# A change to a kernel

A Trainium2 kernel in raw Bass. Each change is traced through the code before it is run; then its result is given, and at the end why.

## The inputs

From the reference program:

~~~python
D_MODEL = 1024
BATCH = 1
SEQ = 512
DEPTH = 2
CHUNK = 64
LEFT_CHUNKS = 8
BAND = LEFT_CHUNKS + 1
N_HEADS = 16
HEAD_DIM = D_MODEL // N_HEADS
D_ATT = N_HEADS * HEAD_DIM
REL_CLIP = 128
N_REL = 2 * REL_CLIP + 1
D_RNN = ((4 * D_MODEL // 3 + 127) // 128) * 128
RNN_BLOCKS = 16
RNN_BLOCK_DIM = D_RNN // RNN_BLOCKS
CONV_WIDTH = 4
LRU_C = 8.0
D_FF = ((8 * D_MODEL // 3 + 127) // 128) * 128
EPS = 1e-6
IN_SPLITS = (D_RNN, 2 * D_RNN, 2 * D_RNN + D_ATT, 2 * D_RNN + 2 * D_ATT,
             2 * D_RNN + 3 * D_ATT, 2 * D_RNN + 3 * D_ATT + D_MODEL)
D_IN = 2 * D_RNN + 3 * D_ATT + 2 * D_MODEL
kernel_name = "hybrid_rglru_chunkattn_macaron"
_drawn_inputs = setup_inputs
def setup_inputs(seed: int = 0) -> dict:
    key = jax.random.key(seed)
    ks = jax.random.split(key, 32)
    nrm = lambda k, shape, scale: jax.random.normal(k, shape, jnp.float32) * scale
    gain = lambda k, shape: 1.0 + 0.02 * jax.random.normal(k, shape, jnp.float32)
    u = jax.random.uniform(ks[9], (DEPTH, D_RNN), jnp.float32, minval=0.9, maxval=0.999)
    a0 = u ** (1.0 / LRU_C)
    return {
        "x": nrm(ks[0], (BATCH, SEQ, D_MODEL), 1.0),
        "norm_ffn1": gain(ks[1], (DEPTH, D_MODEL)),
        "ffn1_w_gate": nrm(ks[2], (DEPTH, D_MODEL, D_FF), D_MODEL ** -0.5),
        "ffn1_w_up": nrm(ks[3], (DEPTH, D_MODEL, D_FF), D_MODEL ** -0.5),
        "ffn1_w_down": nrm(ks[4], (DEPTH, D_FF, D_MODEL), D_FF ** -0.5),
        "norm_mix": gain(ks[5], (DEPTH, D_MODEL)),
        "w_in": nrm(ks[6], (DEPTH, D_MODEL, D_IN), D_MODEL ** -0.5),
        "gate_bias": nrm(ks[7], (DEPTH, 2 * D_MODEL), 0.01),
        "conv_w": nrm(ks[8], (DEPTH, CONV_WIDTH, D_RNN), CONV_WIDTH ** -0.5),
        "conv_b": nrm(ks[10], (DEPTH, D_RNN), 0.01),
        "rg_w_a": nrm(ks[11], (DEPTH, RNN_BLOCKS, RNN_BLOCK_DIM, RNN_BLOCK_DIM), RNN_BLOCK_DIM ** -0.5),
        "rg_b_a": nrm(ks[12], (DEPTH, D_RNN), 0.01),
        "rg_w_x": nrm(ks[13], (DEPTH, RNN_BLOCKS, RNN_BLOCK_DIM, RNN_BLOCK_DIM), RNN_BLOCK_DIM ** -0.5),
        "rg_b_x": nrm(ks[14], (DEPTH, D_RNN), 0.01),
        "rg_lambda": jnp.log(a0) - jnp.log1p(-a0),
        "w_up_a": nrm(ks[15], (DEPTH, D_RNN, D_MODEL), D_RNN ** -0.5),
        "q_gain": gain(ks[16], (DEPTH, HEAD_DIM)),
        "k_gain": gain(ks[17], (DEPTH, HEAD_DIM)),
        "rel_table": nrm(ks[18], (DEPTH, N_HEADS, N_REL), 0.1),
        "w_up_b": nrm(ks[19], (DEPTH, D_ATT, D_MODEL), D_ATT ** -0.5),
        "w_out": nrm(ks[20], (DEPTH, D_MODEL, D_MODEL), D_MODEL ** -0.5),
        "norm_ffn2": gain(ks[21], (DEPTH, D_MODEL)),
        "ffn2_w_gate": nrm(ks[22], (DEPTH, D_MODEL, D_FF), D_MODEL ** -0.5),
        "ffn2_w_up": nrm(ks[23], (DEPTH, D_MODEL, D_FF), D_MODEL ** -0.5),
        "ffn2_w_down": nrm(ks[24], (DEPTH, D_FF, D_MODEL), D_FF ** -0.5),
    }
def setup_inputs(seed=0):
    import zlib
    import numpy as np
    out = dict(_drawn_inputs(seed))
    spreads = {}
    factors = {'norm_ffn1': 4.392,
     'norm_mix': 5.79,
     'gate_bias': 8.0,
     'rg_b_a': 23.293,
     'rg_b_x': 8.0,
     'q_gain': 8.0,
     'k_gain': 8.0,
     'rel_table': 7.362,
     'norm_ffn2': 4.984,
     'conv_b': 3.129}
    for name, (base, spread) in spreads.items():
        noise = np.random.default_rng([zlib.crc32(name.encode()), seed]).standard_normal(out[name].shape)
        drawn = base * np.exp(spread * noise) if base else spread * noise
        out[name] = __import__('jax').numpy.asarray(drawn.astype(out[name].dtype))
    for name, factor in factors.items():
        out[name] = (out[name] * factor).astype(out[name].dtype)
    return out
~~~

## The kernel

This version passes the check below. Parts that the changes do not touch are left out, as marked.

~~~python
from contextlib import ExitStack
import numpy as np
import concourse.bass as bass
from concourse import mybir
F32, F32R = mybir.dt.float32, mybir.dt.float32r
ACT, ALU = mybir.ActivationFunctionType, mybir.AluOpType
P = 128
D, S, DEPTH = 1024, 512, 2
HEADS, HD, CHUNK = 16, 64, 64
REL_CLIP, CONV, LRU_C, EPS = 128, 4, 8.0, 1e-6
RNN = ((4 * D // 3 + P - 1) // P) * P
RB = RNN // 16
FF = ((8 * D // 3 + P - 1) // P) * P
KD, KR, KF, KS = D // P, RNN // P, FF // P, S // P
PAIR = 2 * P
TURNS = FF // PAIR
SLOTS, AHEAD = 4, 3
IDLE_TURNS = (16, 4)
CW = 4 * PAIR
# ... lines 20 to 40 stand in the diff
G11B = [(0, 3), (3, 6), (6, 9), (9, 11)]
UP_A = [G11A, G11A, G11B, G11B]
XR_CHUNKS = (KR // 2) * len(G8) + 1
FFN_CHUNKS = TURNS * 4 + (KD // 2) * len(G22)
MIX_CHUNKS = 2 * XR_CHUNKS + RG_CHUNKS + sum(map(len, UP_A)) + 2 * KD + 2 * KD + KD + KD + KD
CHUNKS = 2 * FFN_CHUNKS + MIX_CHUNKS
BEFORE_ATTENTION = FFN_CHUNKS + MIX_CHUNKS - 3 * KD
PAR, NPAR = {}, 0
for _name, _n in (("ffn1_next", KD), ("mix", KD), ("ffn2", KD), ("gate", 2 * KD), ("conv_w", CONV * KR),
                  ("conv_b", KR), ("b_a", KR), ("b_x", KR), ("lam", KR), ("q_gain", 1), ("k_gain", 1)):
# ... lines 51 to 58 left out
TURNED = [(0, KS * P, (0,)), (KS * P, KS * P, (1, 3)), (2 * KS * P, 2 * P, (2,))]
# ... lines 60 to 64 left out
PER_TURN = {"hi_made": 4, "lo_made": 4, "chunk_begun": 4, "for_dve": 4, "silu_made": 2, "to_split": 2,
            "split_hi": 2, "split_lo": 2,
# ... lines 67 to 75 left out
class Counts:
    def __init__(self, sems, starts):
        self.names = {id(s): n for n, s in sems.items()}
        self.all = {n: Count(starts.get(n, 0)) for n in sems}
        self.open = {}
    def step(self, sem, by=1):
        self.all[self.names[id(sem)]].n += by
    def made(self, sem, by=1):
        self.step(sem, by)
        return by
    def now(self, sem, back=0):
        self.step(sem, -back)
        v = self.all[self.names[id(sem)]].value()
        self.step(sem, back)
        return v
    def next(self, sem, by=1):
        self.step(sem, by)
        return self.now(sem)
    def enter(self, kind, table, reg, first=0):
        self.open[kind] = (table, first, {n: c.n for n, c in self.all.items()})
        for n, c in self.all.items():
            c.loops[kind] = (reg, table.get(n, 0))
            c.n -= first * table.get(n, 0)
    def leave(self, kind, passes):
        table, first, before = self.open.pop(kind)
        for n, c in self.all.items():
            per = table.get(n, 0)
            made = c.n + first * per - before[n]
            assert made in (0, per), (kind, n, made, per)
            c.n = before[n] + made * (passes - first)
            del c.loops[kind]
def trunk(nc, x_in, w_gate1, w_up1, w_down1, w_in, rg_band, w_up_a, w_up_b, w_out, w_gate2, w_up2, w_down2,
# ... lines 108 to 111 left out
    with ctx:
        def sb(name, shape, dt=F32):
            return ctx.enter_context(nc.sbuf_tensor(name, shape, dt))
        def views(*parts):
            made = []
            with ExitStack() as scope:
                for n, (name, shape, dt) in enumerate(parts):
                    made.append(scope.enter_context(nc.sbuf_tensor(name, shape, dt)))
            return made
        def sem(name):
            return ctx.enter_context(nc.semaphore(name))
# ... lines 123 to 134 left out
        h_hi, h_lo = views(("h_hi", [P, KD, S], F32R), ("h_lo", [P, KD, S], F32R))
        y_tok, = views(("y_tok", [P, KS, D], F32))
        sb("h_and_y_tok", [P, 2, KD, S])
        raw = sb("raw", [P, SLOTS, CW])
        whi, wlo = sb("whi", [P, SLOTS, CW], F32R), sb("wlo", [P, SLOTS, CW], F32R)
        tmp = sb("tmp", [P, 2, S])
        square = sb("square", [P, 2, S])
        rstd = square[:, 0, :]
        rstd_mix = sb("rstd_mix", [P, S])
        square_hi, square_lo = sb("square_hi", [P, 2, S], F32R), sb("square_lo", [P, 2, S], F32R)
        R = KR * S
        act_hi, act_lo, gate, _ = views(("act_hi", [P, KF, S], F32R), ("act_lo", [P, KF, S], F32R),
# ... lines 147 to 152 stand in the diff
        q, k, ya_out, gb_out, v, p0, p1, pt0, band2, pt1_tail = views(
            ("q", [P, KD, S], F32), ("k", [P, KD, S], F32), ("ya_out", [P, KD, S], F32), ("gb_out", [P, KD, S], F32),
            ("v", [P, KS, D], F32), ("p0", [P, TRI], F32), ("p1", [P, TRI], F32), ("pt0", [P, TRI], F32),
            ("band2", [P, S], F32), ("pt1_tail", [P, TRI - 2 * S], F32))
        o_hi, o_lo = views(("o_hi", [P, KD, S], F32R), ("o_lo", [P, KD, S], F32R))
        _, m_hi, m_lo = views(("pad_h", [P, 4 * N], F32), ("m_hi", [P, KD, S], F32R), ("m_lo", [P, KD, S], F32R))
        x_tok, _, rel_t = views(("x_tok", [P, KS, D], F32), ("pad_r", [P, 4 * N + KS * D + 3 * TRI - KS * D], F32),
                                ("rel_t", [DEPTH * HEADS, RELROW], F32))
        prob = [p0, p1]
        qk = [q, k]
        pt = [[pt0[:, at:at + width] for at, width, _ in TURNED],
              [square[:, 0, :], square[:, 1, :], pt1_tail[:, :]]]
        bias_of = [tmp[:, 0, :], tmp[:, 1, :], band2[:, :]]
        ps = ctx.enter_context(nc.psum_tensor("ps", [P, 8, S], F32))
        hi_made, lo_made, chunk_begun = sem("hi_made"), sem("lo_made"), sem("chunk_begun")
        raw_loaded = [sem(f"raw_loaded{s}") for s in range(SLOTS)]
        for_act, for_dve = sem("for_act"), sem("for_dve")
        bank_read = [sem(f"bank_read{b}") for b in range(8)]
        silu_made = sem("silu_made")
# ... lines 172 to 178 stand in the diff
        scan_step, soft_step = sem("scan_step"), sem("soft_step")
        lam_exp, decay_made = sem("lam_exp"), sem("decay_made")
        gelu_made, qk_made, qk_rstd = sem("gelu_made"), sem("qk_made"), sem("qk_rstd")
        scored, exp_made, inv_made = sem("scored"), sem("exp_made"), sem("inv_made")
        late_prob, early_prob = sem("late_prob"), sem("early_prob")
        turned, heads_out = [sem(f"turned{e}") for e in range(2)], sem("heads_out")
        gb_made, gb_act, ga_act = sem("gb_made"), sem("gb_act"), sem("ga_act")
        col_turned, xr_scaled = sem("col_turned"), sem("xr_scaled")
        band_masked = sem("band_masked")
        band_loaded = [sem(f"band_loaded{n}") for n in range(BANDS_HELD)]
        par_loaded = sem("par_loaded")
# ... lines 190 to 196 stand in the diff
            "diff_made": diff_made, "drive_made": drive_made, "scan_step": scan_step, "soft_step": soft_step,
            "lam_exp": lam_exp, "decay_made": decay_made, "gelu_made": gelu_made, "qk_made": qk_made,
            "qk_rstd": qk_rstd, "scored": scored, "exp_made": exp_made, "inv_made": inv_made,
            "late_prob": late_prob, "early_prob": early_prob, "heads_out": heads_out,
            "gb_made": gb_made, "gb_act": gb_act, "ga_act": ga_act, "col_turned": col_turned, "xr_scaled": xr_scaled,
            "band_masked": band_masked, "par_loaded": par_loaded,
            **{f"turned{e}": turned[e] for e in range(2)},
            **{f"bank_read{b}": bank_read[b] for b in range(8)},
            **{f"raw_loaded{s}": raw_loaded[s] for s in range(SLOTS)},
            **{f"band_loaded{n}": band_loaded[n] for n in range(BANDS_HELD)}}
        par_free, gain_loaded = sem("par_free"), sem("gain_loaded")
        x_loaded = [sem(f"x_loaded{n}") for n in range(2 * KS)]
        rel_loaded, rel_padded, rel_stored, consts_made = (
            sem("rel_loaded"), sem("rel_padded"), sem("rel_stored"), sem("consts_made"))
        out_made, out_stored = [sem(f"out_made{h}") for h in range(2)], sem("out_stored")
        end_turned = [sem(f"end_turned{h}") for h in range(2)]
# ... lines 213 to 220 left out
        def mix_bank(n):
            return 2 + n % 6
        XR_T, RG_T, YR_T, G_T, UA_T, QK_T = np.cumsum([0, KR, 2 * KR, KR, KD, KD]).tolist()
        V_BANKS = [4, 5, 2, 3, 6, 4, 5, 7]
        UB_T, OUT_T = 0, KD
        TURN_BANK, OUT_BANK, GB_BANK = ((4, 5), (1, 3), (4, 5)), 6, 7
        def score_at(t, e, i):
            b = {3: 2 * e + 1, 2: 2 * e, 1: TURN_BANK[2][e] if t else 2 * e + 1, 0: 2 * e}[i]
            at = 3 * P if i == 0 and t else 0
            return b, slice(at, at + (i + 1) * P)
        block = ctx.enter_context(nc.Block())
        @block.sync
        def _(sp):
            C = counts(lo_made=0)
            place = [0]
            def load(src, shape):
                s = place[0] % SLOTS
                place[0] += 1
                sp.wait_ge(lo_made, C.next(lo_made))
                n = int(np.prod(shape))
                dst = raw[:, s, 0:n].rearrange("p (a b) -> p a b", a=shape[0]) if len(shape) == 2 else raw[:, s, 0:n]
                sp.dma_start(dst, src).then_inc(raw_loaded[s], 16)
# ... lines 243 to 249 left out
            def ffn(w_gate, w_up, w_down, l, behind_first=None):
                g_, u_ = rows(w_gate, KD), rows(w_up, KD)
                if behind_first:
                    for w in (g_, u_):
                        for a, b in G8:
                            load(w[:, bass.ds(l * KD + a, 4), 0:PAIR], (4, PAIR))
                            if w is g_ and a == 0:
                                behind_first()
                first = 1 if behind_first else 0
                with sp.Fori(first, TURNS) as i:
                    C.enter("turn", PER_TURN, i, first)
                    for w in (g_, u_):
                        for a, b in G8:
# ... lines 263 to 268 stand in the diff
                    at = slice(part * D // 2, (part + 1) * D // 2)
                    for n in range(KS):
                        sp.dma_start(x_tok[:, n, at], x_t[:, n, at]).then_inc(x_loaded[part * KS + n], 16)
            for l in range(DEPTH):
                final = l == DEPTH - 1
                if l:
                    sp.wait_ge(par_free, l)
                    sp.dma_start(par[:, :].rearrange("p (a n) -> p a n", a=1),
                                 params.rearrange("l p n -> p l n")[:, bass.ds(l, 1), :]).then_inc(par_loaded, 16)
                ffn(w_gate1, w_up1, w_down1, l, None if l else x_in_tiles)
                win = rows(w_in, KD)
                for base, band in ((XR0, False), (0, True), (YR0, False)):
# ... lines 281 to 286 stand in the diff
                        pairs(w_in, KD, l, base, KR // 2, G8)
                        load(win[:, bass.ds(l * KD, KD), base + (KR - 1) * P:base + KR * P], (KD, P))
                pairs(w_in, KD, l, G0, KD // 2, G8)
                pairs(w_up_a, KR, l, 0, KD // 2, UP_A)
                pairs(w_in, KD, l, Q0, KD, G8)
                sp.wait_ge(band_masked, C.next(band_masked))
                sp.wait_ge(rel_stored, 32)
                def band_of(head):
                    n = head % BANDS_HELD
                    rows_ = rel_band[:, :, :].rearrange("h p n -> p h n")[:, bass.ds(l * HEADS + head, 1), :]
                    for p_, w_ in ((0, S - CHUNK), (CHUNK, S)):
                        sp.dma_start(bias_of[n][p_:p_ + CHUNK, 0:w_].rearrange("p (a n) -> p a n", a=1),
# ... lines 299 to 305 left out
                for t in range(KD + 1):
# ... lines 307 to 310 left out
                    if t >= 2:
                        sp.wait_ge(exp_made, C.next(exp_made, 2 * KS))
# ... lines 313 to 323 left out
            for c, (a, b) in enumerate(ENDS):
                for n in range(2):
                    sp.wait_ge(out_made[n], c + 1)
                    sp.dma_start(out_t[:, n * half:(n + 1) * half, a * P:b * P],
                                 y_tok[:, n * half:(n + 1) * half, a * P:b * P]).then_inc(out_stored, 16)
            sp.wait_ge(out_stored, 2 * len(ENDS) * 16)
        @block.gpsimd
        def _(pool):
# ... lines 332 to 335 left out
            nc.gpsimd.memset(ones[:, :].bitcast(F32), 1.0).then_inc(chunk_begun, AHEAD)
# ... lines 337 to 344 left out
            def lo(c, s):
                pool.wait_ge(hi_made, c + 1)
                nc.gpsimd.tensor_tensor(wlo[:, s, :], raw[:, s, :], whi[:, s, :].bitcast(F32), ALU.subtract
                                        ).then_inc(lo_made, 1)
            for c in range(AHEAD):
                lo(c, c)
            for l in range(DEPTH):
                final = l == DEPTH - 1
                with pool.Fori(0, BEFORE_ATTENTION // SLOTS - 1) as n:
                    for s in range(SLOTS):
                        lo(n * SLOTS + (l * CHUNKS + AHEAD + s), (AHEAD + s) % SLOTS)
                def ring(c):
                    lo(l * CHUNKS + BEFORE_ATTENTION + c, (BEFORE_ATTENTION + c) % SLOTS)
# ... lines 358 to 363 left out
                with pool.Fori(0, (CHUNKS - BEFORE_ATTENTION - KD) // SLOTS - final) as n:
                    for s in range(SLOTS):
                        lo(n * SLOTS + (l * CHUNKS + BEFORE_ATTENTION + KD + AHEAD + s), (AHEAD + s) % SLOTS)
                if final:
                    lo(DEPTH * CHUNKS - 1, SLOTS - 1)
        @block.scalar
        def _(act):
            C = counts()
            place = [0]
            def ring(n=1):
                for _ in range(n):
                    s = place[0] % SLOTS
                    place[0] += 1
                    act.wait_ge(chunk_begun, C.next(chunk_begun))
                    act.wait_ge(raw_loaded[s], C.next(raw_loaded[s], 16))
                    nc.scalar.activation(whi[:, s, :], raw[:, s, :], ACT.Copy).then_inc(hi_made, C.made(hi_made))
            def col(name, j=0):
                return par[:, PAR[name] + j:PAR[name] + j + 1]
            def read(b, dst, func, **how):
                act.wait_ge(for_act, C.next(for_act))
                nc.scalar.activation(dst, ps[:, b, :], func, **how).then_inc(bank_read[b], C.made(bank_read[b]))
            def hi_of(dst, src):
                act.wait_ge(to_split, C.next(to_split))
                nc.scalar.activation(dst, src, ACT.Copy).then_inc(split_hi, C.made(split_hi))
# ... lines 388 to 404 left out
            def high(t, src, gain):
                nc.scalar.activation(h_hi[:, t, :], src, ACT.Identity, scale=gain).then_inc(split_hi, C.made(split_hi))
# ... lines 407 to 411 left out
            def ffn(gains, ends=False, first=None, behind=None, ahead=2):
# ... lines 413 to 415 left out
                if first:
                    first()
# ... lines 418 to 447 left out
            for t in range(KD):
                act.wait_ge(for_act, C.next(for_act))
# ... lines 450 to 452 left out
            for t in range(KD):
                if t < KD // 2:
                    C.step(bank_read[t])
                else:
                    act.wait_ge(split_lo, t + 1)
# ... lines 458 to 470 left out
            for l in range(DEPTH):
# ... lines 472 to 480 left out
                def conv_init(t):
                    act.wait_ge(xr_scaled, C.next(xr_scaled))
                    nc.scalar.activation(u[:, t, :], ps[:, mix_bank(XR_T + t), :], ACT.Identity,
                                         scale=col("conv_w", (CONV - 1) * KR + t), bias=col("conv_b", t)
                                         ).then_inc(conv_begun, C.made(conv_begun))
                def conv_hi(t):
                    C.step(bank_read[mix_bank(XR_T + t)])
                    act.wait_ge(bank_read[mix_bank(XR_T + t)], C.now(bank_read[mix_bank(XR_T + t)]))
                    nc.scalar.activation(u_hi[:, t, :], u[:, t, :], ACT.Copy).then_inc(split_hi, C.made(split_hi))
# ... lines 490 to 506 left out
                for m in range(KR):
                    for g in range(2):
                        while chunks * BPC <= rg_at(m, g)[-1]:
# ... lines 510 to 513 left out
                        read(mix_bank(RG_T + 2 * m + g), gate[:, m % 2, :] if g else r[:, m, :], ACT.Sigmoid,
                             bias=col("b_x" if g else "b_a", m))
                act.wait_ge(bank_read[mix_bank(RG_T + 2 * KR - 1)], C.now(bank_read[mix_bank(RG_T + 2 * KR - 1)]))
# ... lines 517 to 539 left out
                for t in range(KR + 2):
                    if t < KR:
                        b = mix_bank(YR_T + t)
# ... lines 543 to 552 left out
                for t in range(KD):
                    if t % 2 == 0 and t:
                        ring(1 if t == 2 else 2)
                    b = mix_bank(G_T + t)
# ... lines 557 to 562 left out
                for t in range(KD):
                    C.step(bank_read[mix_bank(UA_T + t)])
# ... lines 565 to 574 left out
                for t in range(0, 2 * KD, 2):
                    ring(2)
                    for n in (t, t + 1):
                        b = mix_bank(QK_T + n)
# ... lines 579 to 595 left out
                def exps(t, blocks):
                    for i in blocks:
                        for e in range(2):
                            b, _ = score_at(t, e, i)
# ... lines 600 to 609 left out
                for t in range(KD):
                    for g, parts in enumerate(zip(*pt)):
                        for e, part in enumerate(parts):
# ... lines 613 to 621 left out
                    nc.scalar.activation(o_hi[:, t, :], ps[:, OUT_BANK, :], ACT.Copy
                                         ).then_inc(split_hi, C.made(split_hi))
                    C.step(bank_read[OUT_BANK])
                    C.step(bank_read[GB_BANK])
                for t in range(KD):
# ... lines 627 to 632 left out
                    if t % 2:
                        for n in (t - 1, t):
                            C.step(bank_read[mix_bank(UB_T + n)])
                            hi_of(m_hi[:, n, :], tmp[:, n % 2, :])
                for t in range(KD):
                    if t % 2 == 0:
                        ring(2)
                    renewed(t, mix_bank(OUT_T + t), col("ffn2", t))
                ffn(lambda t: next_gain[:, t:t + 1], final)
            for c, (a, b) in enumerate(ENDS):
# ... lines 643 to 645 left out
        @block.vector
        def _(dve):
# ... lines 648 to 650 left out
            def lo_of(dst, src, hi):
                dve.wait_ge(split_hi, C.next(split_hi))
                nc.vector.tensor_tensor(dst, src, hi.bitcast(F32), ALU.subtract).then_inc(split_lo, C.made(split_lo))
# ... lines 654 to 659 left out
            def low(t, src, gain):
                dve.wait_ge(split_hi, C.next(split_hi))
                nc.vector.scalar_tensor_tensor(h_lo[:, t, :], src, gain, h_hi[:, t, :].bitcast(F32), ALU.mult,
                                               ALU.subtract).then_inc(split_lo, C.made(split_lo))
# ... lines 664 to 669 left out
            def sum_low():
                C.step(square_used)
                dve.wait_ge(norm_hi, C.next(norm_hi))
                nc.vector.scalar_tensor_tensor(square_lo[:, 0, :], square[:, 1, :], 1.0,
                                               square_hi[:, 0, :].bitcast(F32), ALU.mult, ALU.subtract
# ... lines 675 to 681 left out
            def ffn(gain, ends=False, behind=None):
                with dve.Fori(0, TURNS) as i:
# ... lines 684 to 688 left out
                    for m in range(2):
                        dve.wait_ge(split_lo, C.now(split_lo, 1 - m))
# ... lines 691 to 698 left out
                    for m in range(2):
                        at = bass.ds((i * 2 + m) * S, S)
                        lo_of(act_lo[:, :, :].rearrange("p k s -> p (k s)")[:, at], tmp[:, m, :],
                              act_hi[:, :, :].rearrange("p k s -> p (k s)")[:, at])
# ... lines 703 to 739 left out
            for l in range(DEPTH):
# ... lines 741 to 788 left out
                def conv(t):
                    b = mix_bank(XR_T + t)
                    dve.wait_ge(conv_begun, C.next(conv_begun))
                    for back in range(1, CONV):
                        ins = nc.vector.scalar_tensor_tensor(
                            u[:, t, back:S], ps[:, b, 0:S - back], col("conv_w", (CONV - 1 - back) * KR + t),
                            u[:, t, back:S], ALU.mult, ALU.add)
                        if back < CONV - 1:
                            ins.then_inc(conv_step, C.made(conv_step))
                            dve.wait_ge(conv_step, C.now(conv_step))
                        else:
                            ins.then_inc(bank_read[b], C.made(bank_read[b]))
                for t in range(0, KR, 2):
                    both = range(t, min(t + 2, KR))
                    for n in both:
                        xr_out(mix_bank(XR_T + n))
                    dve.wait_ge(xr_scaled, C.now(xr_scaled))
                    if t == 2:
                        dve.wait_ge(col_turned, C.next(col_turned))
                        nc.vector.tensor_copy(rstd_col[:, :], ps[:, 1, 0:S:P]).then_inc(bank_read[1], C.made(bank_read[1]))
# ... lines 809 to 815 stand in the diff
                    dve.wait_ge(bank_read[mix_bank(RG_T + 2 * m + 1)], C.now(bank_read[mix_bank(RG_T + 2 * m + 1)]))
                    nc.vector.tensor_tensor(u[:, m, :], u[:, m, :], gate[:, m % 2, :], ALU.mult
                                            ).then_inc(gated, C.made(gated))
                def yr_out(t):
                    scaled(y[:, t, :], mix_bank(YR_T + t))
                def ga_out(t):
                    scaled(ya_out[:, t, :], mix_bank(G_T + t))
                for m in range(KR + 3):
                    if m in (3, 7, 11):
                        yr_out((m - 3) // 2)
                        yr_out((m - 3) // 2 + 1)
                    if m < KR:
                        dve.wait_ge(logs_made, C.next(logs_made))
                        nc.vector.tensor_tensor(scan[:, m, :], scan[:, m, :], gate[:, m % 2, :], ALU.subtract
# ... lines 830 to 847 left out
                for t in range(KR):
# ... lines 849 to 856 left out
                    lo_of(ya_lo[:, t, :], tmp[:, t % 2, :], ya_hi[:, t, :])
                    if t + 2 < KR:
                        dve.wait_ge(split_lo, C.now(split_lo))
                        gated_h(t + 2)
                dve.wait_ge(split_lo, C.now(split_lo))
# ... lines 862 to 866 left out
                for t in range(KD):
                    b = mix_bank(UA_T + t)
# ... lines 869 to 873 left out
                def square_rest(t):
                    dve.wait_ge(square_made, C.next(square_made))
                    nc.vector.tensor_tensor(square_lo[:, t % 2, :], square[:, t % 2, :],
                                            square_hi[:, t % 2, :].bitcast(F32), ALU.subtract
# ... lines 878 to 885 left out
                for t in range(2 * KD):
                    if t % 2 == 0:
                        for n in (t, t + 1):
                            scaled(qk[n // KD][:, n % KD, :], mix_bank(QK_T + n))
# ... lines 890 to 895 left out
                def biased(t, blocks):
                    if blocks is LATE:
# ... lines 898 to 900 left out
                    for i in blocks:
                        for e in range(2):
# ... lines 903 to 905 left out
                            elif (i, e) == (LATE[0], 0):
                                dve.wait_ge(scored, C.next(scored, 4))
                            elif (i, e) == (LATE[1], 0):
                                dve.wait_ge(scored, C.next(scored, 2))
                            elif (i, e) == (EARLY[0], 0):
# ... lines 911 to 916 left out
                def inverted(blocks):
                    at = slice(min(blocks), max(blocks) + 1)
                    dve.wait_ge(exp_made, C.next(exp_made, 2 * len(blocks)))
                    nc.vector.reciprocal(inv[:, :, at], total[:, :, at]).then_inc(inv_made, C.made(inv_made))
                def normalised(blocks, ready):
                    dve.wait_ge(inv_made, C.now(inv_made))
                    for i in blocks:
# ... lines 924 to 943 left out
                for t in range(KD):
# ... lines 945 to 958 left out
                    dve.wait_ge(split_hi, C.next(split_hi))
                    nc.vector.tensor_tensor(o_lo[:, t, :], ps[:, OUT_BANK, :], o_hi[:, t, :].bitcast(F32), ALU.subtract
                                            ).then_inc(bank_read[OUT_BANK], C.made(bank_read[OUT_BANK]))
                def merged(t):
                    b = mix_bank(UB_T + t)
# ... lines 964 to 972 left out
                for t in range(KD):
                    lo_of(m_lo[:, t, :], tmp[:, t % 2, :], m_hi[:, t, :])
                    if t + 2 < KD:
                        dve.wait_ge(split_lo, C.now(split_lo))
                        merged(t + 2)
                for t in range(KD):
                    b = mix_bank(OUT_T + t)
# ... lines 980 to 989 left out
        @block.tensor
        def _(pe):
            C = counts(square_used=2)
            place = [0]
            begun = [True]
            def chunk():
# ... lines 996 to 998 left out
                begun[0] = False
                return s
            def product(b, w_hi, w_lo, x_hi, x_lo, start, stop):
                ins = pe.matmul(ps[:, b, :], w_hi, x_lo, start=start, stop=False)
                if not begun[0]:
                    ins.then_inc(chunk_begun, C.made(chunk_begun))
                    begun[0] = True
                pe.matmul(ps[:, b, :], w_hi, x_hi, start=False, stop=False)
                return pe.matmul(ps[:, b, :], w_lo, x_hi, start=False, stop=stop)
            def columns(s, at, m):
                return whi[:, s, at + m * P:at + (m + 1) * P], wlo[:, s, at + m * P:at + (m + 1) * P]
            def pair(groups, kt, banks, hi, lo, ready, wait, behind=None):
                for g, (a, z) in enumerate(groups):
                    s = chunk()
                    for m, b in enumerate(banks):
                        if g == 0:
                            pe.wait_ge(bank_read[b], C.now(bank_read[b]))
                        for kk in range(a, z):
                            if wait and m == 0:
                                pe.wait_ge(split_lo, C.next(split_lo))
                            ins = product(b, *columns(s, (kk - a) * PAIR, m), hi[:, kk, :], lo[:, kk, :],
                                          kk == 0, kk == kt - 1)
                        if g == len(groups) - 1:
                            ins.then_inc(ready, C.made(ready))
# ... lines 1023 to 1025 left out
            def single(b, hi, lo, ready):
                s = chunk()
                pe.wait_ge(bank_read[b], C.now(bank_read[b]))
                for kk in range(KD):
                    ins = product(b, *columns(s, kk * P, 0), hi[:, kk, :], lo[:, kk, :], kk == 0, kk == KD - 1)
                ins.then_inc(ready, C.made(ready))
# ... lines 1032 to 1041 left out
            def end_turn(c):
                a, b = ENDS[c]
                for n in range(2):
                    block_ = end_block(n, c)
                    for t in range(KS // 2):
                        for f in range(a, b):
                            at = (n * KS // 2 + t) * P
                            ins = pe.transpose(block_[:, t, (f - a) * P:(f - a + 1) * P], x[:, f, at:at + P], ident[:, :])
                    ins.then_inc(end_turned[n], 1)
# ... lines 1051 to 1074 left out
            def turning(times, n):
                for _ in range(times):
# ... lines 1077 to 1079 left out
            def x_turned(part):
                for n in range(KS):
                    pe.wait_ge(x_loaded[part * KS + n], 16)
                    for t in range(part * KD // 2, (part + 1) * KD // 2):
                        ins = pe.transpose(ps[:, t, n * P:(n + 1) * P], x_tok[:, n, t * P:(t + 1) * P], ident[:, :])
                        if n == KS - 1:
                            ins.then_inc(for_act, C.made(for_act))
# ... lines 1087 to 1091 left out
            for l in range(DEPTH):
# ... lines 1093 to 1097 left out
                def columns_turned(g):
                    if g == 0:
                        pe.wait_ge(rstd_made, C.next(rstd_made))
                        pe.wait_ge(bank_read[1], C.now(bank_read[1]))
                        for n in range(KS):
                            at = slice(n * P, (n + 1) * P)
                            ins = pe.transpose(ps[:, 1, at], rstd_mix[:, at], ident[:, :])
                        ins.then_inc(col_turned, C.made(col_turned))
                        C.step(bank_read[1])
                for t in range(0, KR - 1, 2):
                    pair(G8, KD, (mix_bank(XR_T + t), mix_bank(XR_T + t + 1)), h_hi, h_lo, for_dve, t == 0,
# ... lines 1109 to 1141 stand in the diff
                for t in range(0, KD, 2):
                    pair(G8, KD, (mix_bank(G_T + t), mix_bank(G_T + t + 1)), h_hi, h_lo, for_dve, False)
                for t in range(0, KD, 2):
                    pair(UP_A[t // 2], KR, (mix_bank(UA_T + t), mix_bank(UA_T + t + 1)), ya_hi, ya_lo, for_dve,
                         t == 0)
                def head_sums(t):
                    for n in (t, t + 1):
                        C.step(square_made)
                        pe.wait_ge(square_split, C.next(square_split))
                        pe.wait_ge(bank_read[n % 2], C.now(bank_read[n % 2]))
# ... lines 1152 to 1155 left out
                for t in range(0, 2 * KD, 2):
                    pair(G8, KD, (mix_bank(QK_T + t), mix_bank(QK_T + t + 1)), h_hi, h_lo, for_dve, False)
                    if t:
                        head_sums(t - 2)
                def scores(t, blocks):
                    for i in blocks:
                        for e in range(2):
                            b, _ = score_at(t, e, i)
                            if i or not t:
                                pe.wait_ge(bank_read[b], C.now(bank_read[b]))
                        for e in range(2):
                            b, part = score_at(t, e, i)
                            head = slice(e * HD, (e + 1) * HD)
                            pe.matmul(ps[:, b, part], q[head, t, i * P:(i + 1) * P], k[head, t, 0:(i + 1) * P],
                                      start=True, stop=True).then_inc(scored, C.made(scored))
                    for i in blocks:
                        for e in range(2):
                            C.step(bank_read[score_at(t, e, i)[0]])
                for half in range(2):
                    for a in range(0, KD, 2):
                        s = chunk()
                        for t in range(KS):
# ... lines 1178 to 1180 left out
                            for kk in (a, a + 1):
                                at = (kk - a) * S
                                tok = slice(t * P, (t + 1) * P)
                                w = whi[:, s, at:at + S]
                                ins = pe.matmul(ps[:, b, :], h_lo[:, kk, tok], w, start=kk == 0, stop=False)
                                if not begun[0]:
                                    ins.then_inc(chunk_begun, C.made(chunk_begun))
                                    begun[0] = True
                                pe.matmul(ps[:, b, :], h_hi[:, kk, tok], w, start=False, stop=False)
                                ins = pe.matmul(ps[:, b, :], h_hi[:, kk, tok], wlo[:, s, at:at + S], start=False,
                                                stop=kk == KD - 1)
                            if a == KD - 2:
                                ins.then_inc(for_dve, C.made(for_dve))
# ... lines 1194 to 1201 left out
                def gate_b(kks):
                    if kks[0] == 0:
                        pe.wait_ge(bank_read[GB_BANK], C.now(bank_read[GB_BANK]))
                    for kk in kks:
                        ins = product(GB_BANK, *columns(gb_slot, kk * P, 0), h_hi[:, kk, :], h_lo[:, kk, :],
                                      kk == 0, kk == KD - 1)
                    if kk == KD - 1:
                        ins.then_inc(gb_made, C.made(gb_made))
                        C.step(bank_read[GB_BANK])
                def turn(g):
                    _, _, keys = TURNED[g]
                    for e in range(2):
                        pe.wait_ge(bank_read[TURN_BANK[g][e]], C.now(bank_read[TURN_BANK[g][e]]))
                        at = 0
                        for j in keys:
                            for i in range(j, KS):
                                ins = pe.transpose(ps[:, TURN_BANK[g][e], at:at + P],
                                                   prob[e][:, tri(i) + j * P:tri(i) + (j + 1) * P], ident[:, :])
                                at += P
                        ins.then_inc(turned[e], C.made(turned[e]))
                        C.step(bank_read[TURN_BANK[g][e]])
                def weighted(t):
                    for b in (*TURN_BANK[0], *TURN_BANK[1], OUT_BANK):
                        pe.wait_ge(bank_read[b], C.now(bank_read[b]))
                    for g, (_, _, keys) in enumerate(TURNED):
                        at = 0
                        for j in keys:
                            for e in range(2):
                                head = 2 * t + e
                                ins = pe.matmul(ps[e * HD:(e + 1) * HD, OUT_BANK, j * P:S],
                                                v[:, j, head * HD:(head + 1) * HD], pt[e][g][:, at:at + (KS - j) * P],
                                                start=j == 0, stop=j == TURNED[-1][2][-1])
                            at += (KS - j) * P
                    ins.then_inc(heads_out, C.made(heads_out))
# ... lines 1236 to 1248 left out
                for m in range(2):
                    b = mix_bank(UB_T + m)
                    pe.wait_ge(bank_read[b], C.now(bank_read[b]))
                    for kk in range(*G8[0]):
                        product(b, *columns(s, kk * PAIR, m), o_hi[:, kk, :], o_lo[:, kk, :], kk == 0, False)
                s = chunk()
                pe.wait_ge(bank_read[OUT_BANK], C.now(bank_read[OUT_BANK]))
                for m in range(2):
                    b = mix_bank(UB_T + m)
                    for kk in range(*G8[1]):
                        ins = product(b, *columns(s, (kk - G8[1][0]) * PAIR, m), o_hi[:, kk, :], o_lo[:, kk, :],
                                      False, kk == KD - 1)
                    ins.then_inc(for_dve, C.made(for_dve))
                    C.step(bank_read[b])
                for t in range(2, KD, 2):
                    pair(G8, KD, (mix_bank(UB_T + t), mix_bank(UB_T + t + 1)), o_hi, o_lo, for_dve, False)
                for t in range(0, KD, 2):
                    pair(G8, KD, (mix_bank(OUT_T + t), mix_bank(OUT_T + t + 1)), m_hi, m_lo, for_dve, t == 0)
# ... lines 1267 to 1272 left out
def kernel(**inputs):
    import concourse.bacc as bacc
    from concourse.bass_utils import run_bass_kernel_spmd as run
    a = {n: np.ascontiguousarray(v) for n, v in inputs.items()}
    def tiles(v):
        return v.reshape(DEPTH, -1, P).transpose(0, 2, 1)
    conv = a["conv_w"].reshape(DEPTH, CONV * RNN)
    params = np.concatenate(
        [tiles(v) for v in (np.roll(a["norm_ffn1"], -1, axis=0), a["norm_mix"], a["norm_ffn2"], a["gate_bias"])]
        + [tiles(conv)]
# ... lines 1283 to 1295 stand in the diff
        "x": a["x"], "w_gate1": a["ffn1_w_gate"], "w_up1": a["ffn1_w_up"], "w_down1": a["ffn1_w_down"],
        "w_in": a["w_in"], "rg_band": band, "w_up_a": a["w_up_a"], "w_up_b": a["w_up_b"], "w_out": a["w_out"],
        "w_gate2": a["ffn2_w_gate"], "w_up2": a["ffn2_w_up"], "w_down2": a["ffn2_w_down"], "params": params,
        "rel_rev": rel, "first_gain": tiles(a["norm_ffn1"])[0],
    }
    arrays = {f"in_{n}": np.ascontiguousarray(v) for n, v in arrays.items()}
    nc = bacc.Bacc("TRN2", target_bir_lowering=False, num_devices=1, dynamic_dma_scratch_size=SCRATCH)
    args = [nc.dram_tensor(n, v.shape, mybir.dt.from_np(v.dtype), kind="ExternalInput").ap()
            for n, v in arrays.items()]
    args.append(nc.dram_tensor("out", (1, S, D), F32, kind="ExternalOutput").ap())
    trunk(nc, *args)
    return run(nc, [arrays], core_ids=[0]).results[0]["out"]
~~~

## The check

Each version is built for the chip and then run in the instruction-level simulator with its race detector on. The run must end, and the outputs must be finite and agree with the reference within bounds. A version can fail by a data race, a semaphore race, a deadlock, NaN or inf, wrong values, a read of memory that it has not written, or a refusal by the build. The simulator fills memory that was never written with NaN and refuses most reads of bytes that still belong to an earlier tile. The race detector takes semaphore waits and drains, with what follows from them, as order. Queue order serves between TensorE's matmuls and transposes, except in the row-tile case below; on another engine it does not order a compute instruction's write after an earlier compute instruction's read, whatever the distance. It also counts as data races, when nothing orders them, two engines on one PSUM bank and 32-partition quadrant, reads included; two matmuls from different row tiles of one tiling mode into one bank and quadrant; and two Pool instructions in which different Q7 cores both read or both write the same 16 partitions, the cores being counted from each operand's start partition. A wait on an engine's compute instruction covers its earlier compute instructions. Most reads of SBUF or PSUM bytes last written under another tensor's name are refused, padding included.

## Change 1, to the kernel above

~~~diff
--- before.py
+++ after.py
@@ -20,21 +20,18 @@
 XR0, YR0, Q0 = 0, RNN, 2 * RNN
 K0, V0, G0 = Q0 + D, Q0 + 2 * D, Q0 + 3 * D
 HALF = P // 2
+def neighbours(m):
+    return m * P % RB, -(m + 1) * P % RB
+PACKED = [m for m in range(KR) if all(0 < n <= HALF for n in neighbours(m))]
+PACKS_HELD = 2
 def rg_blocks():
-    blocks = []
-    for m in range(KR):
-        below, above = m * P % RB, -(m + 1) * P % RB
-        if 0 < below <= HALF and 0 < above <= HALF:
-            blocks += [(m, [(0, m, 0, P)]), (m, [(0, m - 1, HALF, P), (1, m + 1, 0, HALF)]),
-                       (m, [(1, m, 0, P)]), (m, [(0, m + 1, 0, HALF), (1, m - 1, HALF, P)])]
-        else:
-            blocks += [(m, [(g, k, 0, P)]) for g in range(2) for k in (m - 1, m, m + 1) if 0 <= k < KR]
-    return blocks
+    return [(m, g, k) for m in range(KR) for g in range(2)
+            for k in ((m, None) if m in PACKED else [k for k in (m - 1, m, m + 1) if 0 <= k < KR])]
 BLOCKS = rg_blocks()
 BPC = CW // P - 1
 RG_CHUNKS = -(-len(BLOCKS) // BPC)
 def rg_at(m, g):
-    return [n for n, (of, parts) in enumerate(BLOCKS) if of == m and any(p[0] == g for p in parts)]
+    return [n for n, block in enumerate(BLOCKS) if block[:2] == (m, g)]
 G8 = [(0, 4), (4, 8)]
 G22 = [(0, 4), (4, 8), (8, 12), (12, 16), (16, 20), (20, 22)]
 G11A = [(0, 4), (4, 8), (8, 11)]
@@ -147,6 +144,8 @@
                                         ("gate", [P, 2, S], F32), ("pad_f", [P, 2048 - 8], F32))
         u, u_hi, u_lo, r = views(("u", [P, KR, S], F32), ("u_hi", [P, KR, S], F32R), ("u_lo", [P, KR, S], F32R),
                                  ("r", [P, KR, S], F32))
+        _, u_parts, _, packed = views(("pad_u", [P, R], F32), ("u_parts", [P, 2, KR, S], F32R), ("pad_g", [P, R + 2 * S], F32),
+                                      ("packed", [P, PACKS_HELD, 2, S], F32R))
         _, scan, y = views(("pad_a", [P, R], F32), ("scan", [P, KR, S], F32), ("y", [P, KR, S], F32))
         ya_hi, _, ya_lo = views(("ya_hi", [P, KR, S], F32R), ("pad_b", [P, 2 * R], F32), ("ya_lo", [P, KR, S], F32R))
         TRI, N = P * (KS * (KS + 1) // 2), KD * S
@@ -172,7 +171,8 @@
         square_made, square_used, rstd_made = sem("square_made"), sem("square_used"), sem("rstd_made")
         square_split = sem("square_split")
         norm_hi, norm_split = sem("norm_hi"), sem("norm_split")
-        halves_done = sem("halves_done")
+        u_split = sem("u_split")
+        pack_loaded = [sem(f"pack_loaded{n}") for n in range(PACKS_HELD)]
         to_split, split_hi, split_lo = sem("to_split"), sem("split_hi"), sem("split_lo")
         conv_begun, conv_step, gated, tanh_made = sem("conv_begun"), sem("conv_step"), sem("gated"), sem("tanh_made")
         logs_made, diff_made, drive_made = sem("logs_made"), sem("diff_made"), sem("drive_made")
@@ -190,7 +190,7 @@
         counted = {
             "hi_made": hi_made, "lo_made": lo_made, "chunk_begun": chunk_begun, "for_act": for_act,
             "silu_made": silu_made, "for_dve": for_dve, "square_made": square_made, "square_used": square_used, "square_split": square_split, "norm_hi": norm_hi, "norm_split": norm_split,
-             "halves_done": halves_done,
+             "u_split": u_split,
             "rstd_made": rstd_made,
             "to_split": to_split, "split_hi": split_hi, "split_lo": split_lo, "conv_begun": conv_begun,
             "conv_step": conv_step, "gated": gated, "tanh_made": tanh_made, "logs_made": logs_made,
@@ -263,6 +263,14 @@
                             load(w[:, bass.ds(l * KD + a, 4), bass.ds(i * PAIR, PAIR)], (4, PAIR))
                     C.leave("turn", TURNS)
                 pairs(w_down, KF, l, 0, KD // 2, G22)
+            def pack(l, i, m):
+                at = l * len(PACKED) + i
+                sp.wait_ge(u_split, l * KR + m + 2)
+                if i >= PACKS_HELD:
+                    sp.wait_ge(for_act, KD + l * 2 * KR + 2 * (PACKED[i - PACKS_HELD] + 1))
+                for to, k in ((0, m - 1), (HALF, m + 1)):
+                    sp.dma_start(packed[to:to + HALF, at % PACKS_HELD, :, :], u_parts[HALF - to:P - to, :, k, :]
+                                 ).then_inc(pack_loaded[at % PACKS_HELD], 16)
             def x_in_tiles():
                 x_t = x_in.rearrange("b (t p) d -> p (b t) d", p=P)
                 for part in range(2):
@@ -281,6 +289,9 @@
                     if band:
                         bands = rg_band.rearrange("l p n -> p l n")
                         for c in range(RG_CHUNKS):
+                            for i, m in enumerate(PACKED):
+                                if c == (2, 2, 5, 6, 7)[i]:
+                                    pack(l, i, m)
                             n = min(BPC, len(BLOCKS) - c * BPC) * P
                             load(bands[:, bass.ds(l, 1), c * BPC * P:c * BPC * P + n], (1, n))
                     else:
@@ -809,7 +820,9 @@
                     for n in both:
                         conv(n)
                     for n in both:
-                        lo_of(u_lo[:, n, :], u[:, n, :], u_hi[:, n, :])
+                        dve.wait_ge(split_hi, C.next(split_hi))
+                        nc.vector.tensor_tensor(u_lo[:, n, :], u[:, n, :], u_hi[:, n, :].bitcast(F32), ALU.subtract
+                                                ).then_inc(u_split, C.made(u_split))
                 for m in range(KR):
                     C.step(bank_read[mix_bank(RG_T + 2 * m)])
                     C.step(bank_read[mix_bank(RG_T + 2 * m + 1)])
@@ -1109,33 +1122,26 @@
                          {0: norm_behind, 2: columns_turned}.get(t))
                 single(mix_bank(XR_T + KR - 1), h_hi, h_lo, for_dve)
                 seen = 0
-                for n, (m, parts) in enumerate(BLOCKS):
+                for n, (m, g, kk) in enumerate(BLOCKS):
                     if n % BPC == 0:
                         s = chunk()
-                    while seen <= max(kk for _, kk, _, _ in parts):
-                        pe.wait_ge(split_lo, C.next(split_lo))
+                    while seen <= (m if kk is None else kk):
+                        pe.wait_ge(u_split, C.next(u_split))
                         seen += 1
-                    for g, _, _, _ in parts:
-                        b = mix_bank(RG_T + 2 * m + g)
-                        if n == rg_at(m, g)[0]:
-                            pe.wait_ge(bank_read[b], C.now(bank_read[b]))
-                    if len(parts) == 2:
-                        pe.wait_ge(halves_done, C.now(halves_done))
-                    at = slice(n % BPC * P, (n % BPC + 1) * P)
-                    for i, (w, u_) in enumerate(((whi, u_lo), (whi, u_hi), (wlo, u_hi))):
-                        for g, kk, r0, r1 in parts:
-                            b = mix_bank(RG_T + 2 * m + g)
-                            done = i == 2 and n == rg_at(m, g)[-1]
-                            ins = pe.matmul(ps[:, b, :], w[r0:r1, s, at], u_[r0:r1, kk, :],
-                                            start=i == 0 and n == rg_at(m, g)[0], stop=done)
-                            if not begun[0]:
-                                ins.then_inc(chunk_begun, C.made(chunk_begun))
-                                begun[0] = True
-                            if done:
-                                ins.then_inc(for_act, C.made(for_act))
-                                C.step(bank_read[b])
-                            elif i == 2 and len(parts) == 2:
-                                ins.then_inc(halves_done, C.made(halves_done))
+                    b = mix_bank(RG_T + 2 * m + g)
+                    first, last = n == rg_at(m, g)[0], n == rg_at(m, g)[-1]
+                    if first:
+                        pe.wait_ge(bank_read[b], C.now(bank_read[b]))
+                    if kk is None:
+                        at = l * len(PACKED) + PACKED.index(m)
+                        pe.wait_ge(pack_loaded[at % PACKS_HELD], (at // PACKS_HELD + 1) * 32)
+                        x_hi, x_lo = packed[:, at % PACKS_HELD, 0, :], packed[:, at % PACKS_HELD, 1, :]
+                    else:
+                        x_hi, x_lo = u_hi[:, kk, :], u_lo[:, kk, :]
+                    ins = product(b, *columns(s, n % BPC * P, 0), x_hi, x_lo, first, last)
+                    if last:
+                        ins.then_inc(for_act, C.made(for_act))
+                        C.step(bank_read[b])
                 for t in range(0, KR - 1, 2):
                     pair(G8, KD, (mix_bank(YR_T + t), mix_bank(YR_T + t + 1)), h_hi, h_lo, for_dve, False)
                 single(mix_bank(YR_T + KR - 1), h_hi, h_lo, for_dve)
@@ -1283,13 +1289,15 @@
         + [tiles(a[n]) for n in ("conv_b", "rg_b_a", "rg_b_x", "rg_lambda")]
         + [np.concatenate([a[n], a[n]], axis=1)[:, :, None] for n in ("q_gain", "k_gain")], axis=2)
     band = np.zeros((DEPTH, P, len(BLOCKS) * P), np.float32)
-    for n, (m, g, kk) in [(n, (m, g, kk)) for n, (m, parts) in enumerate(BLOCKS) for g, kk, _, _ in parts]:
+    for n, m, g, kk, to, lo, hi in [
+            (n, m, g, k, to, lo, hi) for n, (m, g, kk) in enumerate(BLOCKS)
+            for k, to, lo, hi in ([(kk, 0, 0, P)] if kk is not None else [(m - 1, 0, HALF, P), (m + 1, HALF, 0, HALF)])]:
         for blk in range(RNN // RB):
-            r0, r1 = max(blk * RB, kk * P), min((blk + 1) * RB, (kk + 1) * P)
+            r0, r1 = max(blk * RB, kk * P + lo), min((blk + 1) * RB, kk * P + hi)
             c0, c1 = max(blk * RB, m * P), min((blk + 1) * RB, (m + 1) * P)
             if r0 < r1 and c0 < c1:
                 w = a["rg_w_x" if g else "rg_w_a"]
-                band[:, r0 - kk * P:r1 - kk * P, n * P + c0 - m * P:n * P + c1 - m * P] = \
+                band[:, to + r0 - kk * P - lo:to + r1 - kk * P - lo, n * P + c0 - m * P:n * P + c1 - m * P] = \
                     w[:, blk, r0 - blk * RB:r1 - blk * RB, c0 - blk * RB:c1 - blk * RB]
     rel = a["rel_table"][:, :, ::-1].reshape(DEPTH * HEADS, RELW)
     arrays = {
~~~

### Trace

1. The diff, in order.
 - Block table: `neighbours`, `PACKED` and `PACKS_HELD = 2` are new, `BLOCKS` holds `(m, g, k)` with `k = None` for a packed block, and `rg_at` is adapted.
 - SBUF: a further `views` group adds `u_parts` [P, 2, KR, S] and `packed` [P, 2, 2, S], with pads `pad_u` and `pad_g`.
 - Semaphores: `halves_done` goes; `u_split` and `pack_loaded[0..1]` come, and `u_split` enters `counted`.
 - SP: `pack` waits on `u_split` and `for_act`, then issues two DMAs from `u_parts` to `packed`. It is called before rg chunks 2, 2, 5, 6, 7.
 - DVE: the low part of `u` increments `u_split` in place of `split_lo`.
 - PE: the row-tile matmuls and `halves_done` go; `product` runs on `packed` or on `u_hi`/`u_lo`.
 - Host: `band` is filled with the packed row order.

2. Table. RNN = 1408, RB = 88, KR = 11. `neighbours`: m=0 (0, 48), m=1 (40, 8), m=2 (80, 8), m=3 (32, 16), m=5 (24, 24), m=6 (64, 72), m=7 (16, 32), m=9 (8, 40), m=10 (48, 0). So `PACKED` = [1, 3, 5, 7, 9]. Each of these has 4 blocks; m=0 and m=10 have 4 each, and m=2, 4, 6, 8 have 6 each. The total is 20 + 8 + 24 = 52. With BPC = 7, `RG_CHUNKS` = 8, as before, so `CHUNKS` and `BEFORE_ATTENTION` do not move.

3. Host rows. A packed block takes rows 64..127 of tile m-1 into rows 0..63 and rows 0..63 of tile m+1 into rows 64..127. The DMA does the same: `to=0` reads `u_parts[64:128, :, m-1, :]`, and `to=64` reads `u_parts[0:64, :, m+1, :]`. For m=1, the 40 rows below are 88..127 of tile 0 and the 8 above are rows 0..7 of tile 2; both lie inside the halves. Data and weights agree.

4. Addresses of the new views. The group begins where `u` begins. R = 5632 elements. `u` is 0..R, `u_hi` R..2R, `u_lo` 2R..3R, `r` 3R..4R. `gate` in the earlier group follows `act_hi` and `act_lo` (2 × 11264 = 22528 = 4R), hence 22528..23552. `u_parts` covers R..3R, exactly `u_hi` then `u_lo`. `pad_g` ends at 4R + 1024 = 23552, so `packed` is 23552..25600 and does not touch `gate`.

5. Space: `pad_f` ended at 23552 + 2040 = 25592 elements, so the group now reaches 8 elements, 32 bytes, further. Does that overflow? The visible buffers come to 100352 bytes plus 102400 for this group, and `x`, `par`, `SCRATCH` and others stand in left-out lines. The total cannot be formed; growth is 32 bytes. This remains a small risk of a refusal by the build.

6. Who waits on `split_lo` now? DVE used `C.made` inside `lo_of` and PE used `C.next(split_lo)` in the rg loop, KR times each per layer. Both go together, so their counts stay in step. The printed scalar wait is the literal `act.wait_ge(split_lo, t + 1)` before the layers. Other scalar waits are left out.

7. Does the `u_split` wait cover both parts? DVE waits `split_hi`, reads `u_hi`, writes `u_lo`, then increments. For m=1 in layer 0, `pack` waits 0 + 1 + 2 = 3, so tiles 0, 1, 2 are finished. For m=9 it waits 11, all tiles. In layer 1, m=5 waits 11 + 7 = 18. The order of these accesses in time is sound.

8. `packed` slots. In layer 0, m=1 uses slot 0, m=3 slot 1, m=5 slot 0 after `for_act` ≥ 8 + 0 + 4 = 12, which on the printed increments is both gates of m=0 and m=1. PE for m=5 waits `pack_loaded[0]` ≥ (2 // 2 + 1) × 32 = 64. In layer 1, m=1 has at=5, slot 1, wait 96; slot 1 had packs 1 and 3 before, 64. Two DMAs of 16 make 32 each. Whether left-out lines also increment `for_act` is not visible.

9. Deadlock? SP has loaded rg chunks 0..4 before the pack for m=5. Its `for_act` condition needs rg m=1, blocks 4..7, in chunks 0 and 1. The pack for m=7, before chunk 6, needs m=3, blocks 14..17, chunk 2. The pack for m=9, before chunk 7, needs m=5, blocks 24..27, chunk 3. Each is reached with chunks already loaded, and XR chunks precede them all. No cycle appears.

10. PE without row tiles. Every matmul now has K = 128, so two row tiles no longer meet in one bank, the hazard the Trainium skill's PSUM page describes. `product` accumulates with `start` on the first block of (m, g) and `stop` on the last. The removal of `halves_done` opens nothing.

11. Names of the bytes. Under which name are the bytes written that `pack` reads? The source is `u_parts[HALF - to:P - to, :, k, :]`. The writers are `nc.scalar.activation(u_hi[:, t, :], u[:, t, :], ACT.Copy)` and `nc.vector.tensor_tensor(u_lo[:, n, :], u[:, n, :], ...)`. `views` makes each name by its own `nc.sbuf_tensor`, in a scope that closes, so `u_parts` is another tensor over the same bytes and not a slice of one. No line in the diff writes `u_parts`. The check refuses most reads of bytes last written under another tensor's name.

12. Is there a way round that in the code? `.bitcast` elsewhere keeps the tensor; `pt` and `bias_of` slice `square`, `tmp`, `pt1_tail` and `band2` under their own names. Here the very first pack (layer 0, m=1) reads `u_parts[64:128, 0, 0, :]`, last written as `u_hi`, and `u_parts[64:128, 1, 0, :]`, last written as `u_lo`. The two-in-one DMA needs that joint name on every call. The `packed` side is fine: written as `packed` by DMA, read as `packed` by PE.

13. Weighing. Step 11 is met on every schedule, at the first pack, before any packed product. The 32 bytes of step 5 and the unseen counts of steps 6 and 8 are only possible. The expected first failure is the simulator refusing the DMA's read of `u_parts`, as bytes that belong to `u_hi` and `u_lo`.

Verdict before the run: it reads memory that it has not written, or goes out of bounds (chance of passing: 7 in 100).

### Result

The version was refused by the build.

~~~text
ValueError: only gpsimd can initiate dmas that cast (dtypes that differ, or float32r to float32r), but attempted to cast in_=AP(tensor=SBTensorHandle(name='u_parts', shape=VecI64([128, 2, 11, 512]), dtype=dt.float32r, base_partition=0, manual_sbuf_range=None, manual_base_name=None, donated_from=None), offset=720896, ap=[[11264, 64], [5632, 2], [1, 512]], const_val=None, runtime_checks=(), dep_tracking_offset=None) to out=AP(tensor=SBTensorHandle(name='packed', shape=VecI64([128, 2, 2, 512]), dtype=dt.float32r, base_partition=0, manual_sbuf_range=None, manual_base_name=None, donated_from=None), offset=0, ap=[[2048, 64], [512, 2], [1, 512]], const_val=None, runtime_checks=(), dep_tracking_offset=None)
  line 1314, in kernel: trunk(nc, *args)
  line 232, in trunk: @block.sync
  line 294, in _: pack(l, i, m)
  line 272, in pack: sp.dma_start(packed[to:to + HALF, at % PACKS_HELD, :, :], u_parts[HALF - to:P - to, :, k, :]
~~~

## Trying a fix

The message refuses a DMA that SP issues, because float32r to float32r counts as a cast and only gpsimd may cast. Its `in_` is `u_parts`, offset 720896 = 64 * 11264, so partition 64, tile 0; its `out` is `packed`, offset 0: the first copy of the pack for m=1. The change declares both tensors `F32R` and issues the copy in `pack` with `sp.dma_start`. A bit copy is meant, so both sides have to be viewed as `F32`. `.bitcast(F32)` on the two operands does that and leaves `packed` as `F32R` for `product`; moving the copies to Pool would disturb its loops. Behind it stands the name fault of steps 11 and 12: `u_parts` is read, but `u_hi` and `u_lo` were written. One tensor `u_parts`, with those two as slices, supplies the common name.

~~~diff
--- before.py
+++ after.py
@@ -143,8 +143,8 @@
         act_hi, act_lo, gate, _ = views(("act_hi", [P, KF, S], F32R), ("act_lo", [P, KF, S], F32R),
                                         ("gate", [P, 2, S], F32), ("pad_f", [P, 2048 - 8], F32))
-        u, u_hi, u_lo, r = views(("u", [P, KR, S], F32), ("u_hi", [P, KR, S], F32R), ("u_lo", [P, KR, S], F32R),
-                                 ("r", [P, KR, S], F32))
-        _, u_parts, _, packed = views(("pad_u", [P, R], F32), ("u_parts", [P, 2, KR, S], F32R), ("pad_g", [P, R + 2 * S], F32),
-                                      ("packed", [P, PACKS_HELD, 2, S], F32R))
+        u, u_parts, r, _, packed = views(("u", [P, KR, S], F32), ("u_parts", [P, 2, KR, S], F32R),
+                                         ("r", [P, KR, S], F32), ("pad_g", [P, 2 * S], F32),
+                                         ("packed", [P, PACKS_HELD, 2, S], F32R))
+        u_hi, u_lo = u_parts[:, 0, :, :], u_parts[:, 1, :, :]
         _, scan, y = views(("pad_a", [P, R], F32), ("scan", [P, KR, S], F32), ("y", [P, KR, S], F32))
         ya_hi, _, ya_lo = views(("ya_hi", [P, KR, S], F32R), ("pad_b", [P, 2 * R], F32), ("ya_lo", [P, KR, S], F32R))
@@ -270,5 +270,6 @@
                     sp.wait_ge(for_act, KD + l * 2 * KR + 2 * (PACKED[i - PACKS_HELD] + 1))
                 for to, k in ((0, m - 1), (HALF, m + 1)):
-                    sp.dma_start(packed[to:to + HALF, at % PACKS_HELD, :, :], u_parts[HALF - to:P - to, :, k, :]
+                    sp.dma_start(packed[to:to + HALF, at % PACKS_HELD, :, :].bitcast(F32),
+                                 u_parts[HALF - to:P - to, :, k, :].bitcast(F32)
                                  ).then_inc(pack_loaded[at % PACKS_HELD], 16)
             def x_in_tiles():
~~~

Both DMA operands become plain float32, so nothing is cast, and the bytes stay as ACT and DVE rounded them. The slices give writers and pack one tensor name. Addresses stay: `u_parts` at R..3R, `r` at 3R..4R, `packed` at 23552..25600, and the failing build had already got past those allocations. Risks are the literal `for_act` count in layer 1, left-out waits on `split_lo`, and `band2` masking, which now shares bytes with `packed`. A pass is more likely than not. Chance of passing: 66 in 100.

The patched version passed the check.

The run confirms the patch as a whole for the check; it was not run on a chip. The bitcasts cure the refusal and keep the packing, both copies and their waits, with no order added. The hunk that makes `u_hi` and `u_lo` slices of `u_parts` follows the stated name rule, but no run tested it alone. The forecast's risks over the `for_act` count, the waits on `split_lo` and the `band2` masking rested on left-out lines.

## Why change 1 failed

The rule is the build's, and the Trainium skill's DMA page states it too: a float32r source is read as float32, so a float32r destination always casts, and a cast must be issued from GpSimd. Before the change PE read `u_hi` and `u_lo` in place, and no DMA copied them. The values are already rounded, so a plain byte copy loses nothing.

On a chip. The build refuses this version, so no program exists and nothing reaches a chip.

The trace in hindsight. Step 12 went wrong with "The `packed` side is fine: written as `packed` by DMA, read as `packed` by PE". It checked names only and assumed that the DMA itself was legal. Step 7's order in time is right, but it did not look at dtypes either. The declarations `("u_parts", [P, 2, KR, S], F32R)` and `("packed", [P, PACKS_HELD, 2, S], F32R)`, with `sp.dma_start` between them and no `.bitcast`, showed the cast. Step 13 then ranked a simulator refusal first, though a refusal by the build comes earlier.

The alias of step 11 is a second fault by the stated check. It was never run, since the build stopped first, and the patched version does not have it. The 32 bytes of step 5 did no harm: the patched version ends `packed` at the same place and passed.

Step 10's "Every matmul now has K = 128" is true of the rg loop; `scores` still contracts over `HD` = 64 rows. Step 2 gives m=2 as (80, 8), but -384 % 88 is 56, so it is (80, 56); `PACKED` is unchanged, since 80 already exceeds `HALF`.

To carry over. When a change adds a DMA, check both dtypes against the issuing engine: float32r to float32r counts as a cast, even though the two dtypes are equal, and only GpSimd may issue a DMA that casts.
